# A change to a kernel

A Trainium2 kernel in Tile. Each change is traced through the code before it is run; then its result is given, and at the end why.

## The inputs

From the reference program:

~~~python
D_MODEL = 2048
BATCH = 1
SEQ = 256
DEPTH = 2
MEM_TOKENS = 256
EPS = 1e-6
ROPE_THETA = 10000.0
Q_BLOCK = 128
MLA_HEADS = D_MODEL // 256
QK_NOPE_DIM = 128
QK_ROPE_DIM = 64
QK_HEAD_DIM = QK_NOPE_DIM + QK_ROPE_DIM
V_HEAD_DIM = 128
Q_LORA_RANK = D_MODEL // 4
KV_LORA_RANK = D_MODEL // 8
MLA_WIDTH = MLA_HEADS * V_HEAD_DIM
CONV_WIDTH = D_MODEL // 4
CONV_K = 3
MEM_HEADS = 4
MEM_HEAD_DIM = D_MODEL // 16
MEM_WIDTH = MEM_HEADS * MEM_HEAD_DIM
MIX_WIDTH = MLA_WIDTH + CONV_WIDTH + MEM_WIDTH
IN_SPLITS = (Q_LORA_RANK, KV_LORA_RANK, QK_ROPE_DIM, CONV_WIDTH, CONV_WIDTH, CONV_WIDTH, MEM_WIDTH, MIX_WIDTH)
IN_COLS = Q_LORA_RANK + KV_LORA_RANK + QK_ROPE_DIM + 3 * CONV_WIDTH + MEM_WIDTH + MIX_WIDTH
DEPTH_2 = 1
GRID_W = 64
CTX_LEN = 256
N_MIXERS = 3
N_MOD = 6
MLP_HIDDEN = 4 * D_MODEL
NORM_EPS = 1e-6
FNET_GROUPS = 8
FNET_GROUP_DIM = D_MODEL // FNET_GROUPS
HGRN_EXPAND = 128
HGRN_HEADS = D_MODEL // HGRN_EXPAND
HGRN_DK = HGRN_EXPAND
HGRN_CHUNK = 16
def setup_inputs(seed=0):
    out = dict(first_inputs(seed))
    for name, value in second_inputs(seed + 1).items():
        if name != "x":
            out[name + "_2"] = value
    return out
def setup_inputs(seed=0):
    import zlib
    import numpy as np
    out = dict(_drawn_inputs(seed))
    spreads = {}
    factors = {'q_norm_g': 8.0, 'kv_norm_g': 8.0, 'mem_norm_g': 8.0, 'b_mod_2': 6.4, 'norm_g_2': 4.31}
    for name, (base, spread) in spreads.items():
        noise = np.random.default_rng([zlib.crc32(name.encode()), seed]).standard_normal(out[name].shape)
        drawn = base * np.exp(spread * noise) if base else spread * noise
        out[name] = __import__('jax').numpy.asarray(drawn.astype(out[name].dtype))
    for name, factor in factors.items():
        out[name] = (out[name] * factor).astype(out[name].dtype)
    return out
~~~

## The kernel

This version passes the check below. Parts that the changes do not touch are left out, as marked.

~~~python
import math
from contextlib import ExitStack
import numpy as np
import concourse.bass as bass
import concourse.tile as tile
from concourse import mybir
from concourse.masks import make_identity
F32 = mybir.dt.float32
F32R = mybir.dt.float32r
I32 = mybir.dt.int32
AF = mybir.ActivationFunctionType
ALU = mybir.AluOpType
AX = mybir.AxisListType
P = 128
D = 2048
S = 256
KD = D // P
# ... lines 18 to 26 stand in the diff
    c, s = np.cos(ang), np.sin(ang)
    a = np.concatenate([c[:, :128], s[:, :128]], axis=1)
    a[:, 128] = c[:, 128]
    return np.stack([a, c, s]).astype(np.float32)
def two_pi_parts():
    rest, parts = 2.0 * math.pi, []
    for _ in range(3):
# ... lines 34 to 39 left out
class Block:
# ... lines 41 to 45 left out
        self.wp = pool("wp", 1)
        self.tmp = pool("tmp", 1)
        self.ps = pool("ps", 4, space=bass.MemoryType.PSUM)
        self.n = 0
    def nm(self, s):
        self.n += 1
# ... lines 52 to 68 stand in the diff
        raw = self.wp.tile([P, 1024], F32, tag="wr", name=self.nm("wr"), bufs=4)
        hi = self.wp.tile([P, 1024], F32R, tag="wh", name=self.nm("wh"), bufs=3)
# ... lines 71 to 89 stand in the diff
        nc = self.nc
# ... lines 91 to 98 stand in the diff
                for tb in range(2):
                    xh, xl = (at[:, k, h, tb * P:(tb + 1) * P] for h in range(2))
                    o = ps[tb][:, :n]
                    nc.tensor.matmul(o, xh, hi[:, k, :], start=first, stop=False)
                    nc.tensor.matmul(o, xh, lo[:, k, :], start=False, stop=False)
                    nc.tensor.matmul(o, xl, hi[:, k, :], start=False, stop=last)
        for tb in range(2):
            evac(tb, ps[tb][:, :n])
    def mm_feat(self, ps, wh, wl, act, first, last):
        nc = self.nc
        def a():
            nc.tensor.matmul(ps, wh, act.rearrange("p h t -> p (h t)"), start=first, stop=last)
        def b():
            nc.tensor.matmul(ps[:, S:], wl, act[:, 0, :], start=False, stop=False)
        if last and not first:
            b()
            a()
# ... lines 116 to 125 stand in the diff
        for i in range(nk // 4):
            hi, lo = self.wsplit(w3[:, 4 * i:4 * i + 4, c0:c0 + 256])
            for kk in range(4):
                k = 4 * i + kk
                for b in range(2):
                    self.mm_feat(ps[b], hi[:, kk, b * P:(b + 1) * P], lo[:, kk, b * P:(b + 1) * P],
                                 at[k // 2][:, k % 2], k == 0, k == nk - 1)
        for b in range(2):
            evac(b, ps[b])
    def rstd(self, ss, n):
        nc = self.nc
        w = ss.shape[-1]
        v = self.small([P, w])
        r = self.small([P, w])
        nc.vector.tensor_scalar(v, ss, 1.0 / n, EPS, op0=ALU.mult, op1=ALU.add)
# ... lines 141 to 157 stand in the diff
        for tb in range(2):
# ... lines 159 to 165 stand in the diff
        self.nc.scalar.copy(dst[0], src)
        self.nc.vector.tensor_sub(dst[1], src, dst[0].bitcast(F32))
    def transpose_scaled(self, cols, nk, g):
# ... lines 169 to 175 stand in the diff
                    nc.tensor.transpose(ps[:, o:o + P], cols(tb, 2 * kp + j), self.ident)
            at = self.slot([P, 2, 2, S], F32R)
            for j in range(2):
                k = 2 * kp + j
                src = ps[:, j * S:(j + 1) * S]
                nc.scalar.activation(at[:, j, 0, :], src, AF.Copy, scale=g[:, k:k + 1])
                nc.vector.scalar_tensor_tensor(at[:, j, 1, :], in0=src, scalar=g[:, k:k + 1],
                                               in1=at[:, j, 0, :].bitcast(F32), op0=ALU.mult, op1=ALU.subtract)
            out.append(at)
        return out
    def setup(self):
        nc, a, c = self.nc, self.a, self.const
        self.ident = c.tile([P, P], F32, name="ident")
        make_identity(nc, self.ident)
        self.ones = c.tile([P, P], F32, name="ones")
# ... lines 191 to 196 stand in the diff
            r = self.t1([P, P])
            at = 0
            for key, s in items:
# ... lines 200 to 205 left out
            at = 0
# ... lines 207 to 210 left out
    def rope(self):
# ... lines 212 to 218 left out
        ang = self.t1([P, 2, 32])
        for tb in range(2):
# ... lines 221 to 227 stand in the diff
            nc.vector.tensor_scalar(dst, dst, magic, None, op0=ALU.subtract)
        def less(dst, k, unit, src):
            nc.vector.scalar_tensor_tensor(dst, in0=k, scalar=-unit, in1=src, op0=ALU.mult, op1=ALU.add)
# ... lines 231 to 239 left out
            less(r, turn, p, r)
        lim = 3.1415925
# ... lines 242 to 251 stand in the diff
        self.cs = self.const.tile([P, KD], F32, name="cs")
        nc.scalar.activation(t, self.col["c"], AF.Tanh, scale=0.5)
        nc.vector.tensor_scalar(self.cs, self.col["c"], 0.5, None, op0=ALU.mult)
        nc.vector.scalar_tensor_tensor(self.cs, in0=t, scalar=1.0, in1=self.cs, op0=ALU.add, op1=ALU.mult)
        self.wm3 = a["w_mod_2"][0].rearrange("(k p) n -> p k n", p=P)
        self.mod = {}
# ... lines 258 to 261 left out
        for i in (0, 1, 3, 4):
            self.mod[i] = self.const.tile([P, KD], F32, name=f"mod{i}")
    def wmod_steps(self):
# ... lines 265 to 271 stand in the diff
                for k in range(KD):
                    w = self.wp.tile([P, 1024], F32, tag="wmr", name=self.nm("wmr"), bufs=2)
                    nc.sync.dma_start(w, self.wm3[:, k, c0:c0 + 1024])
                    if k == 0:
                        nc.vector.tensor_scalar(acc, w, self.cs[:, 0:1], None, op0=ALU.mult)
                    else:
                        nc.vector.scalar_tensor_tensor(acc, in0=w, scalar=self.cs[:, k:k + 1], in1=acc,
                                                       op0=ALU.mult, op1=ALU.add)
                    if k < KD - 1:
                        yield
# ... lines 282 to 291 stand in the diff
                    ps = self.tp()
                    for j in range(8):
                        nc.tensor.matmul(ps[:, j:j + 1], acc[:, j * P:(j + 1) * P], self.ones[:, 0:1],
# ... lines 295 to 299 left out
    def wmod_tick(self):
        self.credit += self.rate
        while self.credit >= 1.0 and self.wm_done < self.limit:
            self.credit -= 1.0
            self.wmod_until(self.wm_done + 1)
    def wmod_until(self, n):
# ... lines 306 to 334 stand in the diff
            o = self.slot([P, 2, 512])
            og.append(o)
            def evac(tb, ps):
                self.square_sum(ss[:, tb, c:c + 1], ps)
# ... lines 339 to 348 stand in the diff
                nc.tensor.matmul(o, q[:, qb * P:(qb + 1) * P], k, start=(i == 0), stop=(i == len(qk) - 1))
# ... lines 350 to 356 stand in the diff
                                 accum_out=rs[:, qb:qb + 1])
# ... lines 358 to 408 stand in the diff
        for c in range(4):
            nc.sync.dma_start(mt[c], a["mem"][0].rearrange("(b p) n -> p b n", p=P)[:, :, c * 512:(c + 1) * 512])
        ss = self.small([P, 2, 4])
# ... lines 412 to 420 stand in the diff
        mk = self.slot([P, 4, S])
# ... lines 422 to 540 stand in the diff
                for j in (1, 2):
                    nc.vector.scalar_tensor_tensor(cv[:, b], in0=u[:, b, j:j + S], scalar=w(j), in1=cv[:, b],
# ... lines 543 to 592 stand in the diff
                    n = 0
                    for tb in range(2):
                        t = xs[tb, c // 4]
                        f = slice((c % 4) * P, (c % 4 + 1) * P)
                        for xi, ti in ((0, 0), (0, 1), (1, 0)):
# ... lines 598 to 604 stand in the diff
                nc.vector.tensor_tensor(w[:, :, 0], w[:, :, 0], sh[:, c:c + 3:2], op=ALU.add)
                t = self.slot([P, 2, 2, 256], F32R)
                self.split_into((t[:, :, 0, :], t[:, :, 1, :]), w)
                pt[gp, nh] = t
# ... lines 609 to 615 stand in the diff
                    for nh in range(2):
                        for ti, pi in ((0, 0), (0, 1), (1, 0)):
                            nc.tensor.matmul(o, tab[:, nh, ti, m], pt[gp, nh][:, :, pi, cols], start=(n == 0), stop=(n == 5))
                            n += 1
                mm(ps[:, 0:256].rearrange("p (a b) -> p a b", a=2), cg, slice(0, 128))
                mm(ps[:, 256:512].rearrange("p (a b) -> p a b", a=2), sg, slice(128, 256))
                mm(p1[:, 0:2].rearrange("p (a b) -> p a b", a=2), cg, slice(128, 129))
                u = ps[:, 0:256].rearrange("p (a b) -> p a b", a=2)
# ... lines 624 to 630 stand in the diff
                t = self.slot([P, 2, 2, S], F32R)
# ... lines 632 to 653 stand in the diff
                    nc.tensor.transpose(ps[:, o:o + P], xs[:, tb, j * P:(j + 1) * P], self.ident)
            t = self.slot([P, 2, 2, S], F32R)
            for j in range(2):
                k = 2 * kp + j
                h = self.t1([P, S])
                nc.vector.tensor_scalar(h, ps[:, j * S:(j + 1) * S], gs[:, k:k + 1], sh[:, k:k + 1],
# ... lines 660 to 677 stand in the diff
            for c in range(4):
                if q == 0:
                    og.append(self.slot([P, 2, 512]))
                o = og[c]
                def evac(tb, ps):
                    if q == 0:
# ... lines 684 to 704 stand in the diff
        ng = a["norm_g_2"]
# ... lines 706 to 715 left out
                              a["x"][0].rearrange("(b p) n -> p b n", p=P)[:, :, c * 512:(c + 1) * 512])
# ... lines 717 to 738 stand in the diff
                                    kind="ExternalInput").ap()
    out = nc.dram_tensor("out_0_dram", (1, S, D), F32, kind="ExternalOutput").ap()
# ... lines 741 to 745 left out
~~~

## The check

Each version is built for the chip and then run in the instruction-level simulator with its race detector on. The run must end, and the outputs must be finite and agree with the reference within bounds. A version can fail by a data race, a semaphore race, a deadlock, NaN or inf, wrong values, a read of memory that it has not written, or a refusal by the build. The simulator fills memory that was never written with NaN and refuses most reads of bytes that still belong to an earlier tile. Tile gives a tile its slot at its first write; tiles of one tag take their slots in the order in which the code first writes them, while other ready work may be reordered; a deadlock over slots is found when the kernel is built.

## Change 1, to the kernel above

~~~diff
--- before.py
+++ after.py
@@ -18,9 +18,16 @@
 EPS = 1e-6
 NH = 8
 QD = 192
-SLOTS = 27
+SLOTS = 24
 COL_Q, COL_KV, COL_GB, COL_GC, COL_X, COL_QM, COL_G = 0, 512, 832, 1344, 1856, 2368, 2880
-INV_FREQ = (1.0 / (np.float32(10000.0) ** (np.arange(0, 64, 2, dtype=np.float32) / np.float32(64)))).astype(np.float32)
+def inv_freq():
+    f = np.float32
+    return (f(1.0) / (f(10000.0) ** (np.arange(0, 64, 2, dtype=f) / f(64)))).astype(f).reshape(1, 32)
+def half_turns():
+    m = np.zeros((P, P), np.float32)
+    for i in range(P):
+        m[i + 32 if i % 64 < 32 else i - 32, i] = -1.0 if i % 64 < 32 else 1.0
+    return m
 def fourier_tables():
     i = np.arange(256)
     ang = 2.0 * np.pi * ((i[:, None] * i[None, :]) % 256) / 256.0
@@ -52,17 +59,24 @@
         return f"{s}_{self.n}"
     def slot(self, shape, dt=F32):
         return self.main.tile(shape, dt, tag="s4", name=self.nm("s4"))
-    def t1(self, shape, dt=F32):
-        return self.tmp.tile(shape, dt, tag="t1", name=self.nm("t1"), bufs=6)
-    def t2(self, shape, dt=F32):
-        return self.tmp.tile(shape, dt, tag="t2", name=self.nm("t2"), bufs=4)
+    def t(self, tag, bufs, shape, dt=F32):
+        return self.tmp.tile(shape, dt, tag=tag, name=self.nm(tag), bufs=bufs)
+    def half(self, shape, dt=F32):
+        return self.t("g2", 8, shape, dt)
+    def t1(self, shape):
+        return self.t("t1", 2, shape)
     def small(self, shape, dt=F32):
-        return self.tmp.tile(shape, dt, tag="sm", name=self.nm("sm"), bufs=16)
+        return self.t("sm", 16, shape, dt)
     def acc(self):
         return self.ps.tile([P, 512], F32, tag="acc", name=self.nm("acc"), bufs=4)
+    def hs(self):
+        return self.ps.tile([P, 512], F32, tag="hs", name=self.nm("hs"), bufs=2)
     def tp(self):
-        return self.ps.tile([P, 512], F32, tag="tp", name=self.nm("tp"), bufs=4)
-    def wsplit(self, src):
+        return self.ps.tile([P, 512], F32, tag="tp", name=self.nm("tp"), bufs=2)
+    def spread(self):
+        self.flip = not getattr(self, "flip", False)
+        return self.tp() if self.flip else self.acc()
+    def wsplit(self, src, heads=False):
         nc = self.nc
         shp = list(src.shape)
         n = int(np.prod(shp[1:]))
@@ -71,19 +85,17 @@
         lo = self.wp.tile([P, 1024], F32R, tag="wl", name=self.nm("wl"), bufs=3)
         def view(t):
             t = t[:, :n]
-            if len(shp) == 2:
-                return t
-            if len(shp) == 3:
-                return t.rearrange("p (a b) -> p a b", a=shp[1])
-            return t.rearrange("p (a b c) -> p a b c", a=shp[1], b=shp[2])
-        rv = view(raw)
-        if len(shp) == 4:
-            for i in range(shp[1]):
-                nc.sync.dma_start(rv[:, i], src[:, i])
+            return t.rearrange("p (a b) -> p a b", a=shp[1])
+        nc.sync.dma_start(view(raw), src)
+        if heads:
+            cut = lambda t, a, b: view(t)[:, :, a:b].rearrange("p k (h c) -> p k h c", h=2)
+            full = view(raw).rearrange("p k (h c) -> p k h c", h=2)
+            for a, b, part in ((0, 2 * P, full[:, :, :, 0:P]), (2 * P, 2 * QD, full[:, :, :, P:QD])):
+                nc.scalar.copy(cut(hi, a, b), part)
+                nc.vector.tensor_sub(cut(lo, a, b), part, cut(hi, a, b).bitcast(F32))
         else:
-            nc.sync.dma_start(rv, src)
-        nc.scalar.copy(hi[:, :n], raw[:, :n])
-        nc.vector.tensor_sub(lo[:, :n], raw[:, :n], hi[:, :n].bitcast(F32))
+            nc.scalar.copy(hi[:, :n], raw[:, :n])
+            nc.vector.tensor_sub(lo[:, :n], raw[:, :n], hi[:, :n].bitcast(F32))
         self.wmod_tick()
         return view(hi), view(lo)
     def gemm_tok(self, pairs, wsrc, n, evac):
@@ -91,8 +103,6 @@
         ps = [self.acc() for _ in range(2)]
         for i, (at, nk) in enumerate(pairs):
             hi, lo = self.wsplit(wsrc(i))
-            if len(hi.shape) == 4:
-                hi, lo = (t.rearrange("p a b c -> p a (b c)") for t in (hi, lo))
             for k in range(nk):
                 first = i == 0 and k == 0
                 last = i == len(pairs) - 1 and k == nk - 1
@@ -116,10 +126,13 @@
         else:
             a()
             b()
-    def fold(self, ps):
-        t = self.t1([P, S])
-        self.nc.scalar.copy(t, ps[:, S:])
-        return t
+    def fold(self, ps, dst=None):
+        nc = self.nc
+        t = self.t("tf", 3, [P, S])
+        nc.scalar.copy(t, ps[:, S:])
+        dst = t if dst is None else dst
+        nc.vector.tensor_tensor(dst, ps[:, :S], t, op=ALU.add)
+        return dst
     def gemm_feat(self, at, w3, c0, evac):
         ps = [self.acc() for _ in range(2)]
         nk = 2 * len(at)
@@ -141,17 +154,12 @@
         nc.gpsimd.tensor_tensor(r, v, self.mhalf[:, :w], op=ALU.pow)
         return r
     def square_sum(self, out, src):
-        j = self.t2([P, 512])
+        j = self.t("jk", 1, [P, 512], mybir.dt.bfloat16)
         self.nc.scalar.activation(j[:, :src.shape[-1]], src, AF.Square, accum_out=out)
-    def token_rstd(self, x):
-        nc = self.nc
-        ss = self.small([P, 2, 4])
-        for c in range(4):
-            for tb in range(2):
-                self.square_sum(ss[:, tb, c:c + 1], x[:, tb, c * 512:(c + 1) * 512])
+    def sum_rstd(self, ss, n):
         s = self.small([P, 2])
-        nc.vector.tensor_reduce(out=s, in_=ss, axis=AX.X, op=ALU.add)
-        return self.rstd(s, D)
+        self.nc.vector.tensor_reduce(out=s, in_=ss, axis=AX.X, op=ALU.add)
+        return self.rstd(s, n)
     def across(self, r):
         nc = self.nc
         ps = self.tp()
@@ -159,7 +167,7 @@
             dg = self.t1([P, P])
             nc.vector.tensor_scalar(dg, self.ident, r[:, tb:tb + 1], None, op0=ALU.mult)
             nc.tensor.matmul(ps[:, tb * P:(tb + 1) * P], self.ones, dg, start=True, stop=True)
-        rb = self.tmp.tile([P, S], F32, tag="rb", name=self.nm("rb"), bufs=3)
+        rb = self.t("rb", 1, [P, S])
         nc.scalar.copy(rb, ps[:, :S])
         return rb
     def split_into(self, dst, src):
@@ -169,7 +177,7 @@
         nc = self.nc
         out = []
         for kp in range(nk // 2):
-            ps = self.tp()
+            ps = self.spread()
             for j in range(2):
                 for tb in range(2):
                     o = j * S + tb * P
@@ -191,6 +199,10 @@
         nc.vector.memset(self.ones, 1.0)
         self.mhalf = c.tile([P, 2], F32, name="mhalf")
         nc.vector.memset(self.mhalf, -0.5)
+        self.ones_r = c.tile([P, P], F32R, name="ones_r")
+        nc.vector.tensor_copy(self.ones_r, self.ones)
+        self.rot = c.tile([P, P], F32, name="rot")
+        nc.scalar.dma_start(self.rot, a["rot"])
         self.col = {}
         def bring(items, name):
             n = sum(s.shape[0] for _, s in items)
@@ -221,7 +233,7 @@
             nc.vector.tensor_scalar(ang[:, tb], fr, pf[:, tb:tb + 1], None, op0=ALU.mult)
         magic = 1.5 * 2.0 ** 23
         parts = two_pi_parts()
-        w = self.t2([P, 4, 2, 32])
+        w = self.half([P, 4, 2, 32])
         big, near, turn, r = (w[:, i] for i in range(4))
         def nearest(dst, src, unit):
             nc.vector.tensor_scalar(dst, src, 1.0 / unit, magic, op0=ALU.mult, op1=ALU.add)
@@ -242,10 +254,26 @@
         nc.vector.tensor_scalar(r, r, lim, -lim, op0=ALU.min, op1=ALU.max)
         nc.vector.scalar_tensor_tensor(near, in0=r, scalar=-1.0, in1=r, op0=ALU.mult, op1=ALU.max)
         nc.vector.tensor_scalar(near, near, -1.0, math.pi / 2, op0=ALU.mult, op1=ALU.add)
-        self.sin = c.tile([P, 2, 32], F32, name="sin")
-        self.cos = c.tile([P, 2, 32], F32, name="cos")
-        nc.scalar.activation(self.sin, r, AF.Sin)
-        nc.scalar.activation(self.cos, near, AF.Sin)
+        rep = self.half([P, 2, 2, 4, 32])
+        for f, src in ((0, near), (1, r)):
+            nc.scalar.activation(rep[:, f, :, 0], src, AF.Sin)
+            for i in range(1, 4):
+                nc.vector.tensor_copy(rep[:, f, :, i], rep[:, f, :, 0])
+        ps = self.tp()
+        for f in range(2):
+            for tb in range(2):
+                nc.tensor.transpose(ps[:, (2 * f + tb) * P:(2 * f + tb + 1) * P],
+                                    rep[:, f, tb].rearrange("p a b -> p (a b)"), self.ident)
+        self.table = c.tile([P, 2, S], F32, name="table")
+        nc.scalar.copy(self.table.rearrange("p a b -> p (a b)"), ps)
+    def rotate(self, dst, z):
+        nc = self.nc
+        ps = self.tp()
+        nc.tensor.matmul(ps[:, :S], self.rot, z, start=True, stop=True)
+        t = self.t1([P, S])
+        nc.vector.tensor_tensor(t, ps[:, :S], self.table[:, 1], op=ALU.mult)
+        nc.vector.tensor_tensor(dst, z, self.table[:, 0], op=ALU.mult)
+        nc.vector.tensor_tensor(dst, dst, t, op=ALU.add)
     def wmod_init(self):
         nc, a = self.nc, self.a
         t = self.small([P, KD])
@@ -265,7 +293,7 @@
         nc, a = self.nc, self.a
         for i in (1, 0, 4, 3, 2, 5):
             if i in (2, 5):
-                self.mod[i] = self.row_gain(a["norm_g_2"][0, 1:2] if i == 2 else a["norm_g_2"][0, 3:4], i == 2)
+                self.mod[i] = self.row_gain(a["norm_g_2"][0, 1:2] if i == 2 else a["norm_g_2"][0, 3:4])
             for h in range(2):
                 c0 = i * D + h * 1024
                 acc = self.wp.tile([P, 1024], F32, tag="wma", name=self.nm("wma"), bufs=1)
@@ -282,10 +310,14 @@
                 if i in (2, 5):
                     b = self.wp.tile([P, 1024], F32, tag="wmr", name=self.nm("wmr"), bufs=2)
                     nc.sync.dma_start(b[0:1, :], a["b_mod_2"][:, c0:c0 + 1024])
+                    nc.vector.tensor_tensor(acc[0:1, :], acc[0:1, :], b[0:1, :], op=ALU.add)
+                    hi = self.wp.tile([P, 1024], F32R, tag="wh", name=self.nm("wh"), bufs=3)
+                    lo = self.wp.tile([P, 1024], F32R, tag="wl", name=self.nm("wl"), bufs=3)
+                    self.split_into((hi, lo), acc)
                     for j in range(2):
                         ps = self.tp()
-                        nc.tensor.matmul(ps, self.ones, acc[:, j * 512:(j + 1) * 512], start=True, stop=False)
-                        nc.tensor.matmul(ps, self.ones[0:1, :], b[0:1, j * 512:(j + 1) * 512], start=False, stop=True)
+                        nc.tensor.matmul(ps, self.ones_r, hi[:, j * 512:(j + 1) * 512], start=True, stop=False)
+                        nc.tensor.matmul(ps, self.ones_r, lo[:, j * 512:(j + 1) * 512], start=False, stop=True)
                         g = self.mod[i][2 * h + j]
                         nc.vector.tensor_tensor(g, ps, g, op=ALU.mult)
                 else:
@@ -306,29 +338,26 @@
         while self.wm_done < n:
             next(self.wm_gen, None)
             self.wm_done += 1
-    def row_gain(self, row, slots=False):
-        if slots:
-            ts = [self.slot([P, 1024]) for _ in range(2)]
-            parts = [ts[c // 2][:, (c % 2) * 512:(c % 2 + 1) * 512] for c in range(4)]
-        else:
-            t = self.tmp.tile([P, D], F32, tag="gain", name=self.nm("gain"), bufs=1)
-            parts = [t[:, c * 512:(c + 1) * 512] for c in range(4)]
+    def row_gain(self, row):
+        ts = [self.slot([P, 1024]) for _ in range(2)]
+        parts = [ts[c // 2][:, (c % 2) * 512:(c % 2 + 1) * 512] for c in range(4)]
         for c in range(4):
             self.nc.sync.dma_start(parts[c], row[:, c * 512:(c + 1) * 512].to_broadcast([P, 512]))
         return parts
-    def residual(self, x, og, ss, gain, last=None):
-        nc = self.nc
-        s = self.small([P, 2])
-        nc.vector.tensor_reduce(out=s, in_=ss, axis=AX.X, op=ALU.add)
-        r = self.rstd(s, D)
+    def residual(self, x, og, ss, then=None):
+        nc = self.nc
+        r = self.sum_rstd(ss, D)
+        sx = self.small([P, 2, 4])
         for c in range(4):
             for tb in range(2):
                 xc = x[:, tb, c * 512:(c + 1) * 512]
                 nc.vector.scalar_tensor_tensor(xc, in0=og[c][:, tb, :], scalar=r[:, tb:tb + 1], in1=xc,
                                                op0=ALU.mult, op1=ALU.add)
-                if last is not None:
-                    nc.sync.dma_start(last[tb * P:(tb + 1) * P, c * 512:(c + 1) * 512], xc)
-    def project(self, x, pairs, w3, ks, gain):
+                if then is not None:
+                    then(c, tb, xc)
+                self.square_sum(sx[:, tb, c:c + 1], xc)
+        return sx
+    def project(self, x, pairs, w3, ks, gain, then=None):
         nc = self.nc
         og, ss = [], self.small([P, 2, 4])
         for c in range(4):
@@ -339,10 +368,10 @@
                 nc.vector.tensor_tensor(o[:, tb, :], ps, gain[c], op=ALU.mult)
             self.gemm_tok([(t, 2) for t in pairs],
                           lambda i: w3[:, ks[i][0]:ks[i][1] + 1:ks[i][1] - ks[i][0], c * 512:(c + 1) * 512], 512, evac)
-        self.residual(x, og, ss, gain)
+        return self.residual(x, og, ss, then)
     def head(self, qk, scale, v, evac):
         nc = self.nc
-        sc = self.tp()
+        sc = self.hs()
         for qb in range(2):
             o = sc[:, qb * S:(qb + 1) * S]
             for i, (q, k) in enumerate(qk):
@@ -350,7 +379,7 @@
         m = self.small([P, 2])
         nc.vector.tensor_reduce(out=m, in_=sc.rearrange("p (a b) -> p a b", a=2), axis=AX.X, op=ALU.max)
         nc.vector.tensor_scalar(m, m, -scale, None, op0=ALU.mult)
-        p = self.t2([P, 2, S])
+        p = self.t("hp", 2, [P, 2, S])
         rs = self.small([P, 2])
         for qb in range(2):
             nc.scalar.activation(p[:, qb], sc[:, qb * S:(qb + 1) * S], AF.Exp, bias=m[:, qb:qb + 1], scale=scale,
@@ -358,51 +387,30 @@
         nc.vector.reciprocal(rs, rs)
         for qb in range(2):
             nc.vector.tensor_scalar(p[:, qb], p[:, qb], rs[:, qb:qb + 1], None, op0=ALU.mult)
-        ps = self.tp()
+        ps = self.hs()
         for kc in range(2):
             for qb in range(2):
                 o = kc * S + qb * P
                 nc.tensor.transpose(ps[:, o:o + P], p[:, qb, kc * P:(kc + 1) * P], self.ident)
-        pt = self.t2([P, 2, S])
+        pt = self.t("ht", 1, [P, 2, S])
         nc.scalar.copy(pt.rearrange("p a b -> p (a b)"), ps)
-        out = self.tp()
+        out = self.hs()
         for kc in range(2):
             nc.tensor.matmul(out[:, :S], v(kc), pt[:, kc], start=(kc == 0), stop=(kc == 1))
         evac(out[:, :S])
     def gated(self, y, j, out, gate):
         nc = self.nc
-        t = self.t1([P, S])
+        t = self.t("tg", 2, [P, S])
         nc.vector.scalar_tensor_tensor(t, in0=out, scalar=0.5, in1=gate, op0=ALU.mult, op1=ALU.mult)
         self.split_into((y[:, j, 0, :], y[:, j, 1, :]), t)
-    def gate_group(self, at, w3, c0, rb, dst):
+    def gate_group(self, at, w3, c0, dst):
         nc = self.nc
         def evac(b, ps):
-            t = self.fold(ps)
-            z = dst(b)
-            nc.vector.tensor_tensor(z, ps[:, :S], t, op=ALU.add)
-            nc.vector.tensor_tensor(z, z, rb, op=ALU.mult)
-            th = self.t1([P, S])
+            z = self.fold(ps, dst[:, b])
+            th = self.t("tt", 1, [P, S])
             nc.scalar.activation(th, z, AF.Tanh, scale=0.5)
             nc.vector.scalar_tensor_tensor(z, in0=th, scalar=1.0, in1=z, op0=ALU.add, op1=ALU.mult)
         self.gemm_feat(at, w3, c0, evac)
-    def scaled_group(self, at, w3, c0, rb, dst):
-        nc = self.nc
-        def evac(b, ps):
-            t = self.fold(ps)
-            z = dst(b)
-            nc.vector.tensor_tensor(z, ps[:, :S], t, op=ALU.add)
-            nc.vector.tensor_tensor(z, z, rb, op=ALU.mult)
-        self.gemm_feat(at, w3, c0, evac)
-    def rope_apply(self, dst1, dst2, x1, x2, cos, sin, shape):
-        e = self.nc.gpsimd
-        u = self.t2([P, 2] + shape[1:])
-        a, b = u[:, 0], u[:, 1]
-        e.tensor_tensor(a, x1, cos, op=ALU.mult)
-        e.tensor_tensor(b, x2, sin, op=ALU.mult)
-        e.tensor_tensor(dst1, a, b, op=ALU.subtract)
-        e.tensor_tensor(a, x2, cos, op=ALU.mult)
-        e.tensor_tensor(b, x1, sin, op=ALU.mult)
-        e.tensor_tensor(dst2, a, b, op=ALU.add)
     def memory(self, l):
         nc, a = self.nc, self.a
         mt = [self.slot([P, 2, 512]) for _ in range(4)]
@@ -412,9 +420,7 @@
         for c in range(4):
             for tb in range(2):
                 self.square_sum(ss[:, tb, c:c + 1], mt[c][:, tb, :])
-        s = self.small([P, 2])
-        nc.vector.tensor_reduce(out=s, in_=ss, axis=AX.X, op=ALU.add)
-        r = self.rstd(s, D)
+        r = self.sum_rstd(ss, D)
         at = self.transpose_scaled(lambda tb, k: mt[k // 4][:, tb, (k % 4) * P:(k % 4 + 1) * P], KD,
                                    self.col["mem"][:, l * KD:(l + 1) * KD])
         rb = self.across(r)
@@ -422,119 +428,121 @@
         wk = a["w_mk"][l].rearrange("(k p) n -> p k n", p=P)
         wv = a["w_mv"][l].rearrange("(k p) n -> p k n", p=P)
         for g in range(2):
-            self.scaled_group(at, wk, g * 256, rb, lambda b: mk[:, 2 * g + b])
+            def evac(b, ps):
+                z = self.fold(ps, mk[:, 2 * g + b])
+                nc.vector.tensor_tensor(z, z, rb, op=ALU.mult)
+            self.gemm_feat(at, wk, g * 256, evac)
         mv = self.slot([P, 2, 512])
         self.gemm_tok([(t, 2) for t in at], lambda i: wv[:, 2 * i:2 * i + 2, :], 512,
                       lambda tb, ps: nc.scalar.activation(mv[:, tb], ps, AF.Copy, scale=r[:, tb:tb + 1]))
         return mk, mv
-    def layer(self, l, x):
+    def layer(self, l, x, sx, then=None):
         nc, a = self.nc, self.a
         mk, mv = self.memory(l)
         wi = a["w_in"][l].rearrange("(k p) n -> p k n", p=P)
-        at = self.transpose_scaled(lambda tb, k: x[:, tb, k * P:(k + 1) * P], KD,
+        r = self.sum_rstd(sx, D)
+        xs = [self.slot([P, 2, 512]) for _ in range(4)]
+        for c in range(4):
+            for tb in range(2):
+                nc.scalar.activation(xs[c][:, tb], x[:, tb, c * 512:(c + 1) * 512], AF.Copy, scale=r[:, tb:tb + 1])
+        at = self.transpose_scaled(lambda tb, k: xs[k // 4][:, tb, (k % 4) * P:(k % 4 + 1) * P], KD,
                                    self.col["pre"][:, l * KD:(l + 1) * KD])
-        r = self.token_rstd(x)
         xp = [(t, 2) for t in at]
-        zq = self.slot([P, 2, 512])
-        sq = self.small([P, 2])
-        def evac_q(tb, ps):
-            nc.scalar.activation(zq[:, tb], ps, AF.Copy, scale=r[:, tb:tb + 1])
-            self.square_sum(sq[:, tb:tb + 1], zq[:, tb])
-        self.gemm_tok(xp, lambda i: wi[:, 2 * i:2 * i + 2, 0:512], 512, evac_q)
-        rq = self.rstd(sq, 512)
-        zk = self.slot([P, 2, 320])
-        sk = self.small([P, 2])
-        def evac_kv(tb, ps):
-            nc.scalar.activation(zk[:, tb], ps, AF.Copy, scale=r[:, tb:tb + 1])
-            self.square_sum(sk[:, tb:tb + 1], zk[:, tb, 0:256])
-        self.gemm_tok(xp, lambda i: wi[:, 2 * i:2 * i + 2, COL_KV:COL_KV + 320], 320, evac_kv)
-        rk = self.rstd(sk, 256)
-        rb = self.across(r)
-        ql = self.transpose_scaled(lambda tb, k: zq[:, tb, k * P:(k + 1) * P], 4, self.col["q"][:, 4 * l:4 * l + 4])
-        kl = self.transpose_scaled(lambda tb, k: zk[:, tb, k * P:(k + 1) * P], 2, self.col["kv"][:, 2 * l:2 * l + 2])
-        rqb, rkb = self.across(rq), self.across(rk)
-        kp = self.t1([P, 2, 2, 64])
-        self.rope_apply(kp[:, :, 0, 0:32], kp[:, :, 0, 32:64], zk[:, :, 256:288], zk[:, :, 288:320],
-                        self.cos, self.sin, [P, 2, 32])
-        nc.gpsimd.tensor_copy(kp[:, :, 1, :], kp[:, :, 0, :])
+        def latent(c0, n, rank, key, nk):
+            z = self.slot([P, 2, n])
+            sq = self.small([P, 2])
+            def evac(tb, ps):
+                nc.scalar.copy(z[:, tb], ps)
+                self.square_sum(sq[:, tb:tb + 1], z[:, tb, 0:rank])
+            self.gemm_tok(xp, lambda i: wi[:, 2 * i:2 * i + 2, c0:c0 + n], n, evac)
+            rz = self.rstd(sq, rank)
+            for tb in range(2):
+                nc.scalar.activation(z[:, tb, 0:rank], z[:, tb, 0:rank], AF.Copy, scale=rz[:, tb:tb + 1])
+            return z, lambda: self.transpose_scaled(lambda tb, k: z[:, tb, k * P:(k + 1) * P], nk,
+                                                    self.col[key][:, nk * l:nk * l + nk])
+        zq, make_ql = latent(COL_Q, 512, 512, "q", 4)
+        zk, make_kl = latent(COL_KV, 320, 256, "kv", 2)
+        qm = self.slot([P, 4, S])
+        for g in range(2):
+            self.gemm_feat(at, wi, COL_QM + g * 256, lambda b, ps: self.fold(ps, qm[:, 2 * g + b]))
+        ql = make_ql()
+        kl = make_kl()
+        kd = self.t1([P, 2, 2, 64])
+        for i in range(2):
+            nc.gpsimd.tensor_copy(kd[:, :, i, :], zk[:, :, 256:320])
         ps = self.tp()
         for tb in range(2):
-            nc.tensor.transpose(ps[:, tb * P:(tb + 1) * P], kp[:, tb].rearrange("p a b -> p (a b)"), self.ident)
-        kpe = self.tmp.tile([P, S], F32, tag="kpe", name=self.nm("kpe"), bufs=1)
-        nc.scalar.copy(kpe, ps[:, :S])
-        qm = self.slot([P, 4, S])
-        for g in range(2):
-            self.scaled_group(at, wi, COL_QM + g * 256, rb, lambda b: qm[:, 2 * g + b])
-        y = [self.slot([P, 2, 2, S], F32R) for _ in range(2)]
-        y = {6: y[0], 7: y[1]}
-        for g in range(2):
-            gt = self.slot([P, 2, S])
-            self.gate_group(at, wi, COL_G + 1536 + g * 256, rb, lambda b: gt[:, b])
+            nc.tensor.transpose(ps[:, tb * P:(tb + 1) * P], kd[:, tb].rearrange("p a b -> p (a b)"), self.ident)
+        kz = self.t1([P, S])
+        nc.scalar.copy(kz, ps[:, :S])
+        kpe = self.t("kpe", 1, [P, S])
+        self.rotate(kpe, kz)
+        y = {}
+        def mem_pair(g):
+            gt = self.half([P, 2, S])
+            self.gate_group(at, wi, COL_G + 1536 + g * 256, gt)
+            y[6 + g] = self.slot([P, 2, 2, S], F32R)
             for j in range(2):
                 h = 2 * g + j
                 self.head([(qm[:, h], mk[:, h])], P ** -0.5, lambda kc: mv[:, kc, h * P:(h + 1) * P],
                           lambda out: self.gated(y[6 + g], j, out, gt[:, j]))
-        wq = a["w_uq"][l].rearrange("(k p) (h c) -> p k h c", p=P, c=QD)
-        qn = [self.slot([P, 4, S]) for _ in range(2)]
-        def low_rank(lat, hi, lo, nk, dst, rbc):
-            ps = self.acc()
-            for k in range(nk):
-                self.mm_feat(ps, hi(k), lo(k), lat[k // 2][:, k % 2], k == 0, k == nk - 1)
-            t = self.fold(ps)
-            nc.vector.tensor_tensor(dst, ps[:, :S], t, op=ALU.add)
-            nc.vector.tensor_tensor(dst, dst, rbc, op=ALU.mult)
-        for g in range(4):
-            hi, lo = self.wsplit(wq[:, :, 2 * g:2 * g + 2, 0:128])
+        wq = a["w_uq"][l].rearrange("(k p) n -> p k n", p=P)
+        wkv = a["w_ukv"][l].rearrange("(k p) n -> p k n", p=P)
+        def lift(g):
+            qn, kn, vt = (self.half([P, 2, S]) for _ in range(3))
+            qpe = self.t("qpe", 2, [P, S])
+            ps = [self.acc() for _ in range(3)]
+            for i in range(2):
+                hi, lo = self.wsplit(wq[:, 2 * i:2 * i + 2, 2 * g * QD:(2 * g + 2) * QD], heads=True)
+                for kk in range(2):
+                    act, first, last = ql[i][:, kk], i + kk == 0, i + kk == 2
+                    for j in range(3):
+                        e = slice(j * P, (j + 1) * P)
+                        self.mm_feat(ps[j], hi[:, kk, e], lo[:, kk, e], act, first, last)
             for j in range(2):
-                h = 2 * g + j
-                low_rank(ql, lambda k: hi[:, k, j], lambda k: lo[:, k, j], 4, qn[h // 4][:, h % 4], rqb)
-        qpe = self.slot([P, 4, S])
-        def evac_pe(tb, ps):
-            z = self.t2([P, NH, 64])
-            nc.scalar.activation(z.rearrange("p h c -> p (h c)"), ps, AF.Copy, scale=rq[:, tb:tb + 1])
-            o = self.t2([P, NH, 64])
-            cos, sin = (t[:, tb].unsqueeze(1).to_broadcast([P, NH, 32]) for t in (self.cos, self.sin))
-            self.rope_apply(o[:, :, 0:32], o[:, :, 32:64], z[:, :, 0:32], z[:, :, 32:64], cos, sin, [P, NH, 32])
-            pt = self.tp()
-            for i in range(4):
-                nc.tensor.transpose(pt[:, i * P:(i + 1) * P], o[:, 2 * i:2 * i + 2].rearrange("p a b -> p (a b)"),
-                                    self.ident)
-            nc.scalar.copy(qpe[:, :, tb * P:(tb + 1) * P], pt.rearrange("p (a b) -> p a b", a=4))
-        self.gemm_tok([(t, 2) for t in ql], lambda i: wq[:, 2 * i:2 * i + 2, :, 128:192], 512, evac_pe)
-        wkv = a["w_ukv"][l].rearrange("(k p) (h c) -> p k h c", p=P, c=256)
-        kn = [self.slot([P, 4, S]) for _ in range(2)]
-        vt = [self.slot([P, 2, 512]) for _ in range(2)]
-        for g in range(2):
-            hi, lo = self.wsplit(wkv[:, :, 4 * g:4 * g + 4, 0:128])
-            for j in range(4):
-                low_rank(kl, lambda k: hi[:, k, j], lambda k: lo[:, k, j], 2, kn[g][:, j], rkb)
-            self.gemm_tok([(kl[0], 2)], lambda i: wkv[:, :, 4 * g:4 * g + 4, 128:256], 512,
-                          lambda tb, ps: nc.scalar.activation(vt[g][:, tb], ps, AF.Copy, scale=rk[:, tb:tb + 1]))
-        for g in range(4):
-            gt = self.slot([P, 2, S])
-            self.gate_group(at, wi, COL_G + g * 256, rb, lambda b: gt[:, b])
+                self.fold(ps[j], qn[:, j])
+            self.rotate(qpe, self.fold(ps[2]))
+            ps = [self.acc() for _ in range(2)]
+            pv = self.tp()
+            hi, lo = (t.rearrange("p k (h c) -> p k h c", c=P)
+                      for t in self.wsplit(wkv[:, :, g * 512:(g + 1) * 512]))
+            for kk in range(2):
+                for j in range(2):
+                    self.mm_feat(ps[j], hi[:, kk, 2 * j], lo[:, kk, 2 * j], kl[0][:, kk], kk == 0, kk == 1)
+            for tb in range(2):
+                o = pv[:, tb * S:(tb + 1) * S].rearrange("p (a b) -> p a b", a=2)
+                for kk in range(2):
+                    xh, xl = (kl[0][:, kk, h, tb * P:(tb + 1) * P] for h in range(2))
+                    wh, wl = hi[:, kk, 1::2], lo[:, kk, 1::2]
+                    nc.tensor.matmul(o, xh, wh, start=(kk == 0), stop=False)
+                    nc.tensor.matmul(o, xh, wl, start=False, stop=False)
+                    nc.tensor.matmul(o, xl, wh, start=False, stop=(kk == 1))
+            for j in range(2):
+                self.fold(ps[j], kn[:, j])
+            nc.scalar.copy(vt.rearrange("p a b -> p (a b)"), pv)
+            return qn, qpe, kn, vt
+        def main_pair(g, parts):
+            qn, qpe, kn, vt = parts
+            gt = self.half([P, 2, S])
+            self.gate_group(at, wi, COL_G + g * 256, gt)
             y[g] = self.slot([P, 2, 2, S], F32R)
             for j in range(2):
-                h = 2 * g + j
                 e = slice(64 * j, 64 * j + 64)
-                self.head([(qn[h // 4][:, h % 4], kn[h // 4][:, h % 4]), (qpe[e, g], kpe[e])], QD ** -0.5,
-                          lambda kc: vt[h // 4][:, kc, (h % 4) * P:(h % 4 + 1) * P],
+                self.head([(qn[:, j], kn[:, j]), (qpe[e], kpe[e])], QD ** -0.5,
+                          lambda kc: vt[:, kc, j * P:(j + 1) * P],
                           lambda out: self.gated(y[g], j, out, gt[:, j]))
-        gain = self.row_gain(a["post_norm_g"][l:l + 1])
         cw = self.col["conv"][:, 12 * l:12 * l + 12]
-        for g in range(2):
-            gz = self.slot([P, 2, S])
-            u = self.slot([P, 2, S + 2])
+        def conv_half(g):
+            gz = self.half([P, 2, S])
+            u = self.t("u", 1, [P, 2, S + 2])
             nc.gpsimd.memset(u[:, :, 0:1], 0.0)
             nc.gpsimd.memset(u[:, :, S + 1:S + 2], 0.0)
-            self.scaled_group(at, wi, COL_GC + g * 256, rb, lambda b: gz[:, b])
+            self.gemm_feat(at, wi, COL_GC + g * 256, lambda b, ps: self.fold(ps, gz[:, b]))
             def evac_u(b, ps):
                 t = self.fold(ps)
-                nc.vector.tensor_tensor(t, ps[:, :S], t, op=ALU.add)
-                nc.vector.tensor_tensor(t, t, rb, op=ALU.mult)
                 nc.vector.tensor_tensor(u[:, b, 1:S + 1], t, gz[:, b], op=ALU.mult)
             self.gemm_feat(at, wi, COL_X + g * 256, evac_u)
-            cv = self.slot([P, 2, S])
+            cv = self.half([P, 2, S])
             for b in range(2):
                 w = lambda j: cw[:, 4 * j + 2 * g + b:4 * j + 2 * g + b + 1]
                 nc.vector.tensor_scalar(cv[:, b], u[:, b, 0:S], w(0), None, op0=ALU.mult)
@@ -543,50 +551,61 @@
                                                    op0=ALU.mult, op1=ALU.add)
             def evac_b(b, ps):
                 t = self.fold(ps)
-                nc.vector.tensor_tensor(t, ps[:, :S], t, op=ALU.add)
-                nc.vector.tensor_tensor(t, t, rb, op=ALU.mult)
                 nc.vector.tensor_tensor(cv[:, b], cv[:, b], t, op=ALU.mult)
             self.gemm_feat(at, wi, COL_GB + g * 256, evac_b)
-            gt = self.slot([P, 2, S])
-            self.gate_group(at, wi, COL_G + 1024 + g * 256, rb, lambda b: gt[:, b])
+            gt = self.half([P, 2, S])
+            self.gate_group(at, wi, COL_G + 1024 + g * 256, gt)
             y[4 + g] = self.slot([P, 2, 2, S], F32R)
             for b in range(2):
                 self.gated(y[4 + g], b, cv[:, b], gt[:, b])
+        mem_pair(0)
+        lifted = lift(0)
+        mem_pair(1)
+        for g in range(4):
+            main_pair(g, lifted)
+            if g < 3:
+                lifted = lift(g + 1)
+        gain = self.row_gain(a["post_norm_g"][l:l + 1])
+        conv_half(0)
+        conv_half(1)
         if l == 1:
             self.wmod_until(128)
             self.rate, self.limit = 1.0, 160
+            self.fnet_prepare()
         order = (6, 7, 0, 1, 2, 3, 4, 5)
-        self.project(x, [y[i] for i in order], a["w_o"][l].rearrange("(k p) n -> p k n", p=P),
-                     [(2 * i, 2 * i + 1) for i in order], gain)
-    def fnet(self, x):
+        return self.project(x, [y[i] for i in order], a["w_o"][l].rearrange("(k p) n -> p k n", p=P),
+                            [(2 * i, 2 * i + 1) for i in order], gain, then)
+    def fnet_prepare(self):
+        self.tables = []
+        for i in range(3):
+            raw = self.half([P, 2, 256])
+            self.nc.sync.dma_start(raw, self.a["fourier"][i].rearrange("(b p) n -> p b n", p=P))
+            t = self.slot([P, 2, 2, 256], F32R)
+            if i > 0:
+                self.split_into((t[:, :, 0, :], t[:, :, 1, :]), raw)
+            self.tables.append((t, raw))
+        self.xs = {}
+    def fnet_take(self, c, tb, xc):
+        t = self.slot([P, 2, 512], F32R)
+        self.split_into((t[:, 0], t[:, 1]), xc)
+        self.xs[tb, c] = t
+    def fnet(self, x, sx):
         nc, a = self.nc, self.a
-        tb_ = []
-        for i in range(3):
-            raw = self.t2([P, 2, 256])
-            nc.sync.dma_start(raw, a["fourier"][i].rearrange("(b p) n -> p b n", p=P))
-            t = self.slot([P, 2, 2, 256], F32R)
-            self.split_into((t[:, :, 0, :], t[:, :, 1, :]), raw)
-            tb_.append(t)
-        ta, cg, sg = tb_
-        r = self.token_rstd(x)
+        xs = self.xs
+        (ta, raw), (cg, _), (sg, _) = self.tables
+        r = self.sum_rstd(sx, D)
+        for tb in range(2):
+            nc.vector.tensor_scalar(raw[:, tb], raw[:, tb], r[:, tb:tb + 1], None, op0=ALU.mult)
+        self.split_into((ta[:, :, 0, :], ta[:, :, 1, :]), raw)
         gs = self.small([P, KD])
         nc.vector.tensor_scalar(gs, self.mod[1], 1.0, None, op0=ALU.add)
         nc.vector.tensor_tensor(gs, gs, self.col["n0"], op=ALU.mult)
         sh = self.small([P, KD])
         nc.vector.tensor_scalar(sh, self.mod[0], float(S), None, op0=ALU.mult)
-        xs = {}
-        for c in range(4):
-            for tb in range(2):
-                t = self.slot([P, 2, 512], F32R)
-                src = x[:, tb, c * 512:(c + 1) * 512]
-                nc.scalar.activation(t[:, 0], src, AF.Copy, scale=r[:, tb:tb + 1])
-                nc.vector.scalar_tensor_tensor(t[:, 1], in0=src, scalar=r[:, tb:tb + 1], in1=t[:, 0].bitcast(F32),
-                                               op0=ALU.mult, op1=ALU.subtract)
-                xs[tb, c] = t
         pt = {}
         for gp in range(4):
             for nh in range(2):
-                ps = self.tp()
+                ps = self.spread()
                 for j in range(2):
                     c = 2 * (2 * gp + j) + nh
                     o = ps[:, j * 256:(j + 1) * 256]
@@ -598,7 +617,7 @@
                             nc.tensor.matmul(o, t[:, xi, f], ta[:, tb, ti, :], start=(n == 0), stop=(n == 5))
                             n += 1
                 c = 4 * gp + nh
-                w = self.t2([P, 2, 256])
+                w = self.half([P, 2, 256])
                 for j in range(2):
                     nc.scalar.activation(w[:, j], ps[:, j * 256:(j + 1) * 256], AF.Copy,
                                          scale=gs[:, c + 2 * j:c + 2 * j + 1])
@@ -609,7 +628,7 @@
         zt, ks = [], []
         for gp in range(4):
             for mh in range(2):
-                ps, p1 = self.tp(), self.tp()
+                ps, p1 = self.acc(), self.tp()
                 m = slice(mh * P, (mh + 1) * P)
                 def mm(o, tab, cols):
                     n = 0
@@ -624,7 +643,7 @@
                 v = self.t1([P, 2, 128])
                 nc.scalar.copy(v.rearrange("p a b -> p (a b)"), ps[:, 256:512])
                 nc.gpsimd.memset(v[:, :, 0:1], 0.0)
-                z = self.t2([P, 2, 256])
+                z = self.half([P, 2, 256])
                 nc.vector.tensor_tensor(z[:, :, 0:128], u, v, op=ALU.subtract)
                 nc.vector.tensor_tensor(z[:, :, 255:128:-1], u[:, :, 1:128], v[:, :, 1:128], op=ALU.add)
                 nc.vector.tensor_copy(z[:, :, 128], p1[:, 0:2])
@@ -632,22 +651,22 @@
                 self.split_into((t[:, :, 0, :], t[:, :, 1, :]), z)
                 zt.append(t)
                 ks.append((4 * gp + mh, 4 * gp + mh + 2))
-        self.project(x, zt, a["fnet_w_out_2"][0].rearrange("(k p) n -> p k n", p=P), ks, self.mod[2])
-    def mlp(self, x, out):
+        return self.project(x, zt, a["fnet_w_out_2"][0].rearrange("(k p) n -> p k n", p=P), ks, self.mod[2])
+    def mlp(self, x, sx, out):
         nc, a = self.nc, self.a
         w1 = a["w_mlp_in_2"][0].rearrange("(k p) n -> p k n", p=P)
         w2 = a["w_mlp_out_2"][0].rearrange("(k p) n -> p k n", p=P)
-        r = self.token_rstd(x)
+        r = self.sum_rstd(sx, D)
         gs = self.small([P, KD])
         nc.vector.tensor_scalar(gs, self.mod[4], 1.0, None, op0=ALU.add)
         nc.vector.tensor_tensor(gs, gs, self.col["n2"], op=ALU.mult)
         sh = self.mod[3]
         at = []
         for kp in range(8):
-            xs = self.t2([P, 2, 256])
+            xs = self.half([P, 2, 256])
             for tb in range(2):
                 nc.scalar.activation(xs[:, tb], x[:, tb, kp * 256:(kp + 1) * 256], AF.Copy, scale=r[:, tb:tb + 1])
-            ps = self.tp()
+            ps = self.spread()
             for j in range(2):
                 for tb in range(2):
                     o = j * S + tb * P
@@ -660,18 +679,17 @@
                                         op0=ALU.mult, op1=ALU.add)
                 self.split_into((t[:, j, 0, :], t[:, j, 1, :]), h)
             at.append(t)
-        hid = {}
+        hid, parts = {}, 8
         def rise(q):
             hid[q] = []
-            for g in range(8):
+            for g in range(4):
                 t = self.slot([P, 2, 2, S], F32R)
                 hid[q].append(t)
                 def evac(b, ps):
                     s = self.fold(ps)
-                    nc.vector.tensor_tensor(s, ps[:, :S], s, op=ALU.add)
                     nc.vector.scalar_tensor_tensor(s, in0=s, scalar=0.0, in1=s, op0=ALU.max, op1=ALU.mult)
                     self.split_into((t[:, b, 0, :], t[:, b, 1, :]), s)
-                self.gemm_feat(at, w1, q * 2048 + g * 256, evac)
+                self.gemm_feat(at, w1, q * 1024 + g * 256, evac)
         og = []
         ss = self.small([P, 2, 4])
         def fall(q):
@@ -684,21 +702,25 @@
                         nc.scalar.copy(o[:, tb], ps)
                         return
                     nc.vector.tensor_tensor(o[:, tb], ps, o[:, tb], op=ALU.add)
-                    if q == 3:
+                    if q == parts - 1:
                         self.square_sum(ss[:, tb, c:c + 1], o[:, tb])
                         nc.vector.tensor_tensor(o[:, tb], o[:, tb], self.mod[5][c], op=ALU.mult)
                 self.gemm_tok([(t, 2) for t in hid[q]],
-                              lambda i: w2[:, 16 * q + 2 * i:16 * q + 2 * i + 2, c * 512:(c + 1) * 512], 512, evac)
+                              lambda i: w2[:, 8 * q + 2 * i:8 * q + 2 * i + 2, c * 512:(c + 1) * 512], 512, evac)
         rise(0)
-        rise(1)
-        fall(0)
-        rise(2)
-        fall(1)
-        rise(3)
-        fall(2)
-        self.wmod_until(192)
-        fall(3)
-        self.residual(x, og, ss, None, last=out)
+        for q in range(1, parts):
+            rise(q)
+            if q == parts - 1:
+                self.wmod_until(192)
+            fall(q - 1)
+        fall(parts - 1)
+        r = self.sum_rstd(ss, D)
+        for tb in range(2):
+            for c in range(4):
+                xc = x[:, tb, c * 512:(c + 1) * 512]
+                nc.vector.scalar_tensor_tensor(xc, in0=og[c][:, tb, :], scalar=r[:, tb:tb + 1], in1=xc,
+                                               op0=ALU.mult, op1=ALU.add)
+                nc.sync.dma_start(out[tb * P:(tb + 1) * P, c * 512:(c + 1) * 512], xc)
     def run(self):
         nc, a = self.nc, self.a
         self.setup()
@@ -717,22 +739,27 @@
         self.rope()
         self.wmod_init()
         self.rate, self.limit = 0.54, 128
-        for l in range(2):
-            self.layer(l, x)
+        sx = self.small([P, 2, 4])
+        for c in range(4):
+            for tb in range(2):
+                self.square_sum(sx[:, tb, c:c + 1], x[:, tb, c * 512:(c + 1) * 512])
+        sx = self.layer(0, x, sx)
+        sx = self.layer(1, x, sx, self.fnet_take)
         self.wmod_until(160)
-        self.fnet(x)
+        sx = self.fnet(x, sx)
         self.rate, self.limit = 0.2, 192
-        self.mlp(x, a["out"])
+        self.mlp(x, sx, a["out"])
 _INS = ["x", "mem", "positions", "pre_norm_g", "w_in", "q_norm_g", "w_uq", "kv_norm_g", "w_ukv", "conv_w",
         "mem_norm_g", "w_mk", "w_mv", "w_o", "post_norm_g", "c_2", "w_mod_2", "b_mod_2", "norm_g_2",
         "w_mlp_in_2", "w_mlp_out_2", "fnet_w_out_2"]
+_CONSTS = [("inv_freq", inv_freq), ("fourier", fourier_tables), ("rot", half_turns)]
 def kernel(**inputs):
     import concourse.bacc as bacc
     from concourse.bass_utils import run_bass_kernel_spmd
     nc = bacc.Bacc("TRN2", target_bir_lowering=False, num_devices=1)
     arrays, args = {}, {}
     given = [(n, np.ascontiguousarray(inputs[n])) for n in _INS]
-    given += [("inv_freq", INV_FREQ.reshape(1, 32)), ("fourier", fourier_tables())]
+    given += [(n, f()) for n, f in _CONSTS]
     for name, arr in given:
         arrays[f"in_{name}_dram"] = arr
         args[name] = nc.dram_tensor(f"in_{name}_dram", arr.shape, mybir.dt.from_np(arr.dtype),
~~~

### Trace

1. Hunks in order.
   - Constants: `SLOTS` 27→24, `inv_freq`/`half_turns` functions.
   - Helpers: new tags `g2` (8), `t1` (6→2), `tf`, `jk`, `hp`, `ht`, `tg`, `tt`, `u`, `qpe`. PSUM is acc 4, hs 2, tp 2, with `spread()` alternating.
   - `wsplit` loses its 4-D path and gains `heads=True`.
   - `fold` now adds. `square_sum` writes a bf16 junk tile. `sum_rstd` replaces `token_rstd`.
   - Setup adds `ones_r` and `rot`. Rope builds a transposed `table`, and `rotate` is new.
   - wmod's row sums go through F32R splits, and gain rows always use slots.
   - `residual` returns square sums and takes `then`.
   - Layer: x is scaled before the transpose, `latent`, `lift`, `main_pair`, `conv_half`.
   - fnet tables and x splits are prepared early. mlp goes from 4 to 8 parts.
   - Runner: a `rot` input.

2. Do 24 slots hold the live tiles?
   - Memory: mt 4 + at 8, then mk and mv, so at most 14.
   - Layer: mk, mv, `xs` 4, at 8 = 14. After `xs` goes: 10 + zq, zk, qm = 13, then ql 2 + kl 1 = 16. With y growing to 6 in the main pairs: 2+8+1+2+1+6 = 20 at most.
   - Conv: at 8 + gain 2 + y 8 = 18.
   - Layer 1 project: y 8, gain 2, cg and sg 2, mod[2] 2, og 4 = 18. `ta` is not yet written, so it holds nothing.
   - Residual: y and gain are dead. 4+2+2 plus eight `fnet_take` tiles = 16.

3. Slots in fnet and mlp.
   - fnet: xs 8 + tables 3 + mod[2] 2 + pt 8 = 21. Second loop: cg, sg, mod 2, pt 8, zt 8 = 20.
   - mlp: at 8, hid[0] 4, hid[1] 4, og 4, mod[5] 2 = 22. At `rise(2)`, hid[0] is finished: 22 again. At q=7 the same 22.
   - The credit left from fnet (`self.credit += self.rate` runs even at the limit) lets one tick run all 32 steps. That writes only mod[5]'s two slots, which are already counted. No order needs a 25th.

4. Smaller tags.
   - g2: lifted qn, kn, vt 3 + gt 1 = 4. `main_pair(g, lifted)` is emitted before `lift(g + 1)`. Table raws are 3, one of them held until fnet, where each step adds one w. Eight suffice.
   - t1 with 2: kd, kz and rotate's t: kd's last read is the transpose, ahead of t. `dg` is single. In rope, `ang` and perhaps `fr` share it, but the lines that create `fr` are left out and nothing is inferred from them.
   - rb with 1: `across` is called only in `memory`.
   - wh/wl with 3: wsplit's current pair plus one wmod pair, whose matmuls are issued before the caller's.
   - sm with 16: `sx` survives memory's ss, s, v, r, well below sixteen.

5. SBUF space, in bytes per partition.
   - main 24·4096 = 98304. wp 16384+12288+12288+8192+4096 = 53248. x 16384.
   - tmp: 16384+2048+3072+1024+1024+4096+2048+2048+1024+1024+2048+2080+1024 = 38944.
   - Sum 206880. Constants: ident, ones, ones_r, rot 2048; table 2048; mhalf 32, cs 64, mods 256 = 4448, giving 211328.
   - The Trainium skill's SBUF page leaves about 208 KiB, so about 1,500 remain for the `col` columns. Gains, conv, c, norms and b_mod are about 212 to 244 floats, under 1 KiB. It fits narrowly; the exact col lines are left out.
   - Against the old sum (110592+53248+16384+27648+1376 for old ident, ones, sin/cos and mhalf, +320 = 209568), growth is 1760 bytes.

6. PSUM: 4+2+2 = 8 banks. `lift` holds 3 acc, folds all, then takes 2 acc and one tp. `pv` is first written after its wsplit, so wmod's tp use lies before it. In head, sc is done at the exp, before `ps` is transposed into and `out` follows, so two hs serve. fnet's second loop pairs one acc with one tp.

7. Accumulation groups. `first, last = i + kk == 0, i + kk == 2`: (0,0) first, (1,1) last, and each j owns a bank. In `pv`, tb=0 runs all six matmuls before tb=1's `start=True`. That start clears the bank's bits after the first half is complete, and nothing adds to that half again.

8. `heads` layout. Source is [P,2,384], n=768. `cut(0,256)` is p k 2 128 and takes `full[..., 0:P]`; `cut(256,384)` is p k 2 64. All 768 columns of hi and lo are written. j=0 and 1 are the nope parts, j=2 stacks pe0 over pe1, which matches `qpe[64j:64j+64]`. For wkv, c=128 makes h = nope, v, nope, v. `2 * j` and `1::2` select them properly.

9. Rotation. out[i] = Σ rot[p,i]·z[p]: for i%64<32 it is −z[i+32], otherwise z[i−32]. Then z·cos + out·sin gives x1cos−x2sin and x2cos+x1sin. `rep[:, f, tb]` transposes to partition 32·copy+c, so every 32-row group has the frequencies. f=0 comes from `near`, the cosine. kd doubles zk's 256:320 for both heads, and that span is not rescaled by rz, as before.

10. Scaling moved. Pre-scaling x by r replaces each rb multiply in all consumers. Memory's keys retain `rb` and its values retain `r`. In fnet, token sums use `raw[:, tb] * r[:, tb]`, and tokens are the contraction rows, so unscaled xs is right. `sx` is measured after the x update.

11. wmod rows: b is added to partition 0 only, then ones sums all partitions through hi+lo, so the bias counts once. b is written in row 0 only and read in row 0 only. ones_r is F32R through tensor_copy.

12. bf16 junk: `accum_out` targets F32 small tiles. The ScalarE tables page says that the accumulator adds fp32 results, so the narrow output is unused data in SBUF. Is a low-precision check triggered? The accumulating destination itself is F32.

13. Operand legality: each DVE op here has at most one PSUM tensor (`ps[:, :S]` with t or table). The gpsimd copies, memsets and pow are in SBUF. `u`'s columns 0 and 257 are memset and the middle is written by `evac_u` before conv reads.

14. mlp indices: w1 at q·1024+g·256, w2 at 8q+2i, q to 7 reaches 63. `parts - 1` gates the square sum and mod[5]. `wmod_until(192)` precedes fall(7).

15. Weighing: no fault was found. Residual risks are the narrow SBUF sum and t1's two buffers in unseen rope lines. The riskiest new access is the early-held fnet `raw`, read after layer 1; `for tb in range(2): nc.vector.tensor_scalar(raw[:, tb], ...)` reads a g2 tile still held out of eight. A pass is forecast.

Verdict before the run: it passes the check (chance of passing: 82 in 100).

### Result

The version passed the check.

## Why change 1 passed

A near version was refused by the build:

~~~text
ValueError: Not enough space for pool "tmp" with 40.03125 kb per partition, max_allocated=0 in MemoryType.SB. There was 38.65625 kb per partition left
  Pool allocated at kernel.py:50
  line 769, in kernel: with tile.TileContext(nc) as tc, ExitStack() as ctx:
~~~

From that version to this one:

~~~diff
--- before.py
+++ after.py
@@ -155,5 +155,5 @@
         return r
     def square_sum(self, out, src):
-        j = self.t("jk", 1, [P, 512])
+        j = self.t("jk", 1, [P, 512], mybir.dt.bfloat16)
         self.nc.scalar.activation(j[:, :src.shape[-1]], src, AF.Square, accum_out=out)
     def sum_rstd(self, ss, n):
@@ -408,5 +408,5 @@
         def evac(b, ps):
             z = self.fold(ps, dst[:, b])
-            th = self.t("tt", 2, [P, S])
+            th = self.t("tt", 1, [P, S])
             nc.scalar.activation(th, z, AF.Tanh, scale=0.5)
             nc.vector.scalar_tensor_tensor(z, in0=th, scalar=1.0, in1=z, op0=ALU.add, op1=ALU.mult)
~~~

The narrowest place is SBUF space for the pool `tmp`. The near version asked for 40.03125 kb with 38.65625 kb left, 1.375 kb too much. Two lines differ. `self.t("jk", 1, [P, 512], mybir.dt.bfloat16)` halves a 2048-byte tile to 1024. `self.t("tt", 1, [P, S])` drops one of two 1024-byte buffers. Each saves 1 kb, so neither alone would fit. Together they give 38.03125 kb, or 38944 bytes, and leave 0.625 kb (640 bytes).

The savings cost no correctness. The `jk` tile is only the elementwise output of the Square activation and nothing reads it; the sum goes to `accum_out=out`, an F32 small tile. The ScalarE tables page says the accumulator adds the fp32 results, and the affine and Square are computed in fp32. `th` is written and read inside one `evac`, so with one buffer the next tile waits for the earlier read and no cycle arises.

The deciding rule, that a pool must fit in what is left per partition, comes from the message. The SBUF page gives about 208 KiB usable.

On a chip. No chip run of this version is shown, and a pass in the simulator leaves that open.

The trace in hindsight. Step 5 decided it: its `tmp` sum of 38944 bytes is exactly 38.03125 kb, the near version's figure less 2 kb.

False steps:
- Step 5, "+1376 for old ident, ones, sin/cos and mhalf": 1024+512+32 = 1568, so the old sum is 209760 and the growth 1568, not 1760.
- Step 4, "`dg` is single": `across` makes two, which two `t1` buffers hold.
- Step 4, "one wmod pair": the 32-step burst of step 3 spans both halves of `i == 5`, so two pairs; with the caller's that is three, and three buffers suffice.

The `fr` and `col` doubts in steps 4 and 5 rested on left-out lines. The pass settles the fit, and that the build accepts the bf16 output asked about in step 12.

To carry over. When a change retags and resizes buffers in a nearly full SBUF, add each tag's buffers times its largest tile in bytes, padded to a multiple of 32, and check that a tile shrunk to a narrower dtype is a junk output whose values nothing reads, or that its readers tolerate the rounding.
